# A change to a kernel

A Trainium2 kernel in raw Bass. Each change is traced through the code before it is run; then its result is given, and at the end why.

## The inputs

From the reference program:

~~~python
D_MODEL = 1024
BATCH = 1
SEQ = 512
DEPTH = 2
DEC_BATCH = 8
DEC_SEQ = 4
PAST_LEN = 2048
PAGE_SIZE = 128
N_EVEN = (DEPTH + 1) // 2
N_ODD = DEPTH // 2
HEAD_DIM = 64
A_HEADS = 8
A_KV_HEADS = 2
A_GROUP = A_HEADS // A_KV_HEADS
A_Q_W = A_HEADS * HEAD_DIM
A_KV_W = A_KV_HEADS * HEAD_DIM
WINDOW = 128
N_BUCKETS = 32
MAX_DISTANCE = 128
SG_GROUPS = 4
SG_GROUP_DIM = 128
SG_WIDTH = SG_GROUPS * SG_GROUP_DIM
CHUNK = 128
IN_EVEN = A_Q_W + 2 * A_KV_W + 2 * SG_WIDTH
MIX_EVEN = A_Q_W + SG_WIDTH
C_WIDTH = 512
CONV_WIDTH = 3
MLA_HEADS = 8
NOPE_DIM = 64
ROPE_DIM = 32
V_DIM = 64
Q_LORA = 768
KV_LORA = 256
ROPE_THETA = 10000.0
MLA_BLOCK = 128
IN_ODD = 3 * C_WIDTH + Q_LORA + KV_LORA + ROPE_DIM
MIX_ODD = C_WIDTH + MLA_HEADS * V_DIM
D_FF = 2816
EPS = 1e-6
NEG = -1e30
kernel_name = 'hybrid_swa_sgu_conv_mla_decoder_step'
~~~

The reference program's inputs, by name, type and shape:

~~~text
x_prompt: float32 [1, 512, 1024]
x_sample: float32 [8, 4, 1024]
cache_swa_k: float32 [1, 8, 128, 2, 64]
cache_swa_v: float32 [1, 8, 128, 2, 64]
state_conv: float32 [1, 8, 2, 512]
cache_mla_ckv: float32 [1, 160, 128, 256]
cache_mla_kpe: float32 [1, 160, 128, 32]
page_table: int32 [8, 16]
rel_bias: float32 [32, 8]
ffn1_norm: float32 [2, 1024]
ffn1_w_gate: float32 [2, 1024, 2816]
ffn1_w_up: float32 [2, 1024, 2816]
ffn1_w_down: float32 [2, 2816, 1024]
mix_norm: float32 [2, 1024]
ffn2_norm: float32 [2, 1024]
ffn2_w_gate: float32 [2, 1024, 2816]
ffn2_w_up: float32 [2, 1024, 2816]
ffn2_w_down: float32 [2, 2816, 1024]
even_w_in: float32 [1, 1024, 1792]
even_w_out: float32 [1, 1024, 1024]
attn_sinks: float32 [1, 8]
sgu_ln_g: float32 [1, 512]
sgu_ln_b: float32 [1, 512]
sgu_w: float32 [1, 4, 128, 128]
sgu_b: float32 [1, 4, 128]
odd_w_in: float32 [1, 1024, 2592]
odd_w_out: float32 [1, 1024, 1024]
conv_w: float32 [1, 3, 512]
mla_q_norm: float32 [1, 768]
mla_w_uq: float32 [1, 768, 768]
mla_kv_norm: float32 [1, 256]
mla_w_uk: float32 [1, 256, 8, 64]
mla_w_uv: float32 [1, 256, 8, 64]
final_norm: float32 [1024]
~~~

## The kernel

This version passes the check below. Parts that the changes do not touch are left out, as marked.

~~~python
from contextlib import ExitStack
import numpy as np
import concourse.bass as bass
from concourse import mybir
F32 = mybir.dt.float32
F32R = mybir.dt.float32r
I32 = mybir.dt.int32
ACT = mybir.ActivationFunctionType
ALU = mybir.AluOpType
AX = mybir.AxisListType.X
P = 128
D = 1024
SEQ = 512
DB, DS = 8, 4
NS = DB * DS
T = SEQ + NS
TH = T // 2
DT = D // P
D_FF = 2816
CHUNKS = 2
FT = D_FF // P // CHUNKS
# ... lines 22 to 24 left out
HEADS = 8
# ... lines 26 to 28 left out
BLOCKS = SEQ // WIN
SGW = 512
SGT = SGW // P
CT = 4
Q_LORA = 768
QT = Q_LORA // P
KV_LORA = 256
KT = KV_LORA // P
NOPE, ROPE, VD = 64, 32, 64
QK = NOPE + ROPE
PAGES = 16
PAGE = 128
N_POOL = 160
GROUPS = 2
GB = DB // GROUPS
# ... lines 44 to 51 stand in the diff
Q_TILE, K_TILE, V_TILE, U_TILE = 4, 8, 9, 10
ODD_IN = 3 * CT + QT + KT + 1
FFN_K = ([DT] * (2 * FT) + [FT] * DT) * CHUNKS
# ... lines 55 to 58 left out
START = dict(zip(("f0", "even", "f1", "f2", "odd", "f3"),
# ... lines 60 to 68 left out
def decoder_step(nc, d):
    ctx = ExitStack()
    with ctx:
        base = (nc.sbuf_base + 255) // 256 * 256
        top = [base]
        def at(name, shape, dt, offset):
            return nc.alloc_sbuf_tensor_at(name, shape, dt, offset=offset)
        def size(shape):
            return 4 * int(np.prod(shape[1:]))
# ... lines 78 to 82 left out
        region_h = top[0]
# ... lines 84 to 91 left out
        w_hi = [place(f"w_hi{s}", [P, FT * P], F32R) for s in range(2)]
        w_lo = [place(f"w_lo{s}", [P, FT * P], F32R) for s in range(2)]
        gate = place("gate", [P, T])
        silu = place("silu", [P, T])
        up = place("up", [P, T])
# ... lines 97 to 101 left out
        ident = place("ident", [P, P])
# ... lines 103 to 107 left out
        def region(start, end):
            cur = [start]
            def put(name, shape, dt=F32):
                t = at(name, shape, dt, cur[0])
                cur[0] += (size(shape) + 31) // 32 * 32
                assert cur[0] <= end, (name, cur[0], end)
                return t
            return put
        put = region(region_hid, end_hid)
        mix_hi = put("mix_hi", [P, DT, T], F32R)
        mix_lo = put("mix_lo", [P, DT, T], F32R)
        spare = region_hid + 2 * size([P, DT, T])
        put = region(spare, end_hid)
        k_cache = put("k_cache", [P, DB, WIN])
        v_cache = put("v_cache", [P, DB, P])
        put = region(region_e, end_e)
# ... lines 124 to 145 left out
        put = region(v_ln.manual_sbuf_range[0], end_e)
# ... lines 147 to 149 left out
        put = region(region_h, end_h)
# ... lines 151 to 157 left out
        put = region(region_hid, end_hid)
        q_bd = at("q_bd", [P, DB, NS], F32, spare + 2 * size([P, DB, WIN]))
        put = region(spare, end_hid)
        w_uk_t = put("w_uk_t", [NOPE, HEADS, KV_LORA])
        cos = put("cos", [P, T])
        sin = put("sin", [P, T])
        put = region(region_e, end_e)
# ... lines 165 to 167 left out
        ckv = put("ckv", [P, KT, T])
# ... lines 169 to 172 left out
        w_uk = put("w_uk", [P, KT, HEADS * NOPE])
        w_uv = put("w_uv", [P, KT, HEADS * VD])
# ... lines 175 to 178 left out
        causal_s = put("causal_s", [P, GROUPS, NS])
# ... lines 180 to 182 left out
        s_new = put("s_new", [P, GROUPS, NS])
# ... lines 184 to 192 left out
        p_n = put("p_n", [P, GROUPS, NS])
# ... lines 194 to 196 left out
        put = region(region_h, end_h)
        qk = put("qk", [P, HEADS, T + SEQ])
        qf, kf = qk[:, :, 0:T], qk[:, :, T:T + SEQ]
        o_acc = [put("o_acc0", [P, KV_LORA]), None]
        put = region(region_e, end_cq)
        v_mla = put("v_mla", [P, BLOCKS, HEADS * VD])
        p_mla = put("p_mla", [P, 10, P])
        p_mla_t = put("p_mla_t", [P, 10, P])
        KEYS, VALS = [QK, 4, 3, PAGE], [P, GB, KV_LORA]
# ... lines 206 to 226 stand in the diff
        acc = [ps[:, 2 * s:2 * s + 2, :] for s in range(2)]
        def sem(name):
            return ctx.enter_context(nc.semaphore(name))
        raw_landed = [sem(f"raw_landed{s}") for s in range(2)]
        w_hi_done = sem("w_hi_done")
        w_lo_done = sem("w_lo_done")
        panel_done = sem("panel_done")
        acc_read = sem("acc_read")
# ... lines 235 to 247 left out
        vals_landed = [sem(f"vals_landed{s}") for s in range(V_SLOTS)]
# ... lines 249 to 252 left out
        stored_conv = sem("stored_conv")
# ... lines 254 to 291 left out
        ckv_done = sem("ckv_done")
# ... lines 293 to 295 left out
        kf_done = sem("kf_done")
        vm_ready = sem("vm_ready")
        vm_done = sem("vm_done")
        mla_scored = sem("mla_scored")
        mla_max = sem("mla_max")
        mla_exp = sem("mla_exp")
        mla_prob = sem("mla_prob")
        mla_turned = sem("mla_turned")
        mla_copied = sem("mla_copied")
# ... lines 305 to 310 stand in the diff
        new_exp = sem("new_exp")
        scored = [sem(f"scored{b}") for b in range(GB)]
        s_max = sem("s_max")
# ... lines 314 to 316 left out
        s_added = sem("s_added")
        valued = [sem(f"valued{b}") for b in range(GB)]
# ... lines 319 to 325 left out
        def acc_of(slot, rows=P):
# ... lines 327 to 334 left out
        S_EVEN, S_ODD = START["even"], START["odd"]
        EVEN_OUT, ODD_UQ = S_EVEN + EVEN_IN, S_ODD + ODD_IN
        ODD_OUT = ODD_UQ + HEADS
# ... lines 338 to 342 left out
        CONV_PIECE, MLA_PIECE, MLA_S_PIECE = EVEN_PIECES, EVEN_PIECES + CT, EVEN_PIECES + CT + HEADS
        SWA_TILES, SGU_TILES = list(range(GROUP)), list(range(GROUP, DT))
        CONV_TILES, MLA_TILES = list(range(CT)), list(range(CT, DT))
        TURN_ORDER = [(j, i) for j in range(BLOCKS) for i in range(j, BLOCKS)]
        BY_LENGTH = list(reversed(range(BLOCKS)))
        MLA_BANK = {3: (0, 0), 2: (1, 0), 1: (2, 0), 0: (2, 2 * P)}
        def mla_scores(i, k0=0):
            bank, at0 = MLA_BANK[i]
# ... lines 351 to 356 stand in the diff
            return GROUPS + r + 1
        EVEN_LOADS = 16 * (1 + 4 + 7 + 4)
        ODD_LOADS = 16 * (7 + 1)
        def panel_cols(n):
            return PANEL_K[n] * P
        def page_numbers(eng, at):
            return nc.values_load_multi_w_load_instructions(table[0:1, at:at + 4], engines=(eng.engine,), min_val=0, max_val=N_POOL - 1)[1]
# ... lines 364 to 371 stand in the diff
                before = u - K_SLOTS
                eng.wait_ge(scored[before % GB], scored_after(before // GB))
            for i, page in enumerate(page_numbers(eng, 4 * u)):
# ... lines 375 to 397 stand in the diff
        def _(sp):
            def load_panel(n, slot, cols, src, first=False):
                if not first:
                    sp.wait_ge(w_lo_done, n - 1)
                sp.dma_start(raw[slot][:, 0:cols], src).then_inc(raw_landed[slot], 16)
# ... lines 403 to 414 left out
            def load_matrix(start, w, first=0, end=None):
                for t in range(first, w.shape[0] if end is None else end):
                    load_panel(start + t, (start + t) % 2, panel_cols(start + t), w[t])
            for t, name in ((gains, "gains"), (eps, "eps")):
                sp.dma_start(t[:], d[name]).then_inc(gains_landed, 16)
            for c in range(DT // X_PIECE):
# ... lines 421 to 423 left out
                sp.dma_start(x[:, piece, :], d["xT"][:, piece, :]).then_inc(x_landed[c], 16)
            load_ffn(START["f0"], d["gu1"], d["down1"], 0, first=True)
            load_matrix(S_EVEN, d["even_in"])
            sp.dma_start(d["o_kc"], d["k_nat"][:, DS:WIN]).then_inc(copied, 16)
            sp.dma_start(d["o_vc"], d["v_nat"][:, DS:WIN]).then_inc(copied, 16)
            load_matrix(EVEN_OUT, d["even_out"])
# ... lines 430 to 438 stand in the diff
                sp.wait_ge(valued[b], GROUPS * (PAGES + 1))
            load_matrix(ODD_OUT, d["odd_out"], 2)
            load_ffn(START["f3"], d["gu2"], d["down2"], 1)
            for t in range(DT):
                sp.wait_ge(y_done, t + 1)
                sp.dma_start(d["o_y"][:, t, :], y[:, t, :]).then_inc(stored, 16)
            sp.wait_ge(stored, 16 * DT)
            sp.wait_ge(copied, 32)
            sp.wait_ge(stored_even, 16 * 5)
            sp.wait_ge(stored_conv, 16 * 2)
            sp.wait_ge(stored_odd, 16 * 2)
        @block.tensor
        def _(pe):
            def panel(n, slot, rhs_hi, rhs_lo, tiles, wait_input=None, m=P, begin=True, end=True, token_halves=(0, 1), stop=None):
                if begin:
                    pe.wait_ge(w_lo_done, n + 1)
                    if not (isinstance(n, int) and n < 2):
                        pe.wait_ge(acc_read, n - 1)
# ... lines 457 to 465 left out
                if end:
                    last.then_inc(panel_done, 1)
# ... lines 468 to 516 left out
            def turn_g(tt):
                rows = P if tt < BLOCKS else NS
# ... lines 519 to 638 left out
            def nope_keys(p):
                if p >= 2:
                    pe.wait_ge(kf_done, 2 * p - 1)
                for c in range(KT):
                    last = pe.matmul(ps[:, 4 + p % 2, :], w_uk[:, c, p * P:(p + 1) * P], ckv[:, c, 0:SEQ],
# ... lines 644 to 655 stand in the diff
                if h == 0:
                    pe.wait_ge(kf_done, HEADS + 1)
                    pe.wait_ge(q_done, HEADS)
                for k in range(first, end):
# ... lines 660 to 662 left out
                    pe.matmul(mla_scores(i), qf[0:QK, h, i * P:(i + 1) * P], kf[0:QK, h, 0:(i + 1) * P],
                              start=True, stop=True).then_inc(mla_scored, 1)
            def mla_turn(h, k):
                if k == 0:
# ... lines 667 to 679 stand in the diff
                for j in range(BLOCKS):
                    s = TURN_ORDER.index((j, j))
                    pe.wait_ge(mla_copied, 3 * h + (s + BLOCKS - j - 1) // 4 + 1)
                    last = pe.matmul(ps[r:r + VD, 4, j * P:SEQ], v_mla[:, j, h * VD:(h + 1) * VD], p_mla_t[:, s:s + BLOCKS - j, :],
# ... lines 684 to 731 stand in the diff
                        if j == 0:
                            pe.wait_ge(keys_landed[u % K_SLOTS], 64 * (u // K_SLOTS + 1))
                        q = NS * b
                        last = pe.matmul(ps[q:q + NS, 5, :], qa[0:QK, j, g * GB + b, :], keys[u % K_SLOTS][:, :, j, :],
                                         start=(j == 0), stop=(j == 2))
                        if j == 2:
                            last.then_inc(scored[b], 1)
# ... lines 739 to 745 stand in the diff
                    pe.wait_ge(o_lat_done, 1)
                for k in range(4):
                    last = pe.transpose(ps[:, 6, k * P:(k + 1) * P], p_s[:, k * PAGE:(k + 1) * PAGE], ident[:])
                last.then_inc(s_turned, 1)
            def value_row(r):
                pe.wait_ge(s_copied, r + 1)
# ... lines 752 to 761 stand in the diff
                pe.wait_ge(s_copied, min(ROWS * (g + 1) + 1, ALL_ROWS))
                for c in range(KT):
                    last = pe.transpose(ps[:, 6, c * P:(c + 1) * P], o_acc[g][:, c * P:(c + 1) * P], ident[:])
                last.then_inc(o_turned, 1)
            def out_begin(t):
                n = ODD_OUT + t
                pe.wait_ge(mix_done, MLA_PIECE + HEADS)
                panel(n, n % 2, mix_hi, mix_lo, CONV_TILES, end=False)
                panel(n, n % 2, mix_hi, mix_lo, MLA_TILES, begin=False, end=False, token_halves=(0,), stop=True)
            def attend():
                for h in range(HEADS):
                    mla_turn(h, 0)
# ... lines 774 to 788 stand in the diff
                out_begin(0)
                value_row(ALL_ROWS - 1)
# ... lines 791 to 800 left out
            def odd():
# ... lines 802 to 811 left out
                for h in range(HEADS):
                    n = ODD_UQ + h
# ... lines 814 to 816 left out
                    if h == 0:
                        pe.wait_ge(rms_done, stat(4) + 1)
                        stats(sumsq_steps(4) + QT + KT)
# ... lines 820 to 837 stand in the diff
            ffn(*FFNS[0])
            even()
# ... lines 840 to 845 left out
        def _(act):
            def split_hi(n, slot, cols):
                act.wait_ge(raw_landed[slot], 8 * (n - slot) + 16)
                if not (isinstance(n, int) and n < 2):
                    act.wait_ge(panel_done, n - 1)
                act.activation(w_hi[slot][:, 0:cols], raw[slot][:, 0:cols], ACT.Copy).then_inc(w_hi_done, 1)
# ... lines 852 to 863 left out
            def ffn(start, f, norm):
                for c in range(CHUNKS):
                    n0 = start + c * (2 * FT + DT)
                    h0 = (f * CHUNKS + c) * FT
                    def tile(i, cols):
                        split_hi(n0 + 2 * i + 2, n0 % 2, cols)
                        act.wait_ge(acc_read, n0 + 2 * i + 1)
                        act.activation(silu[:], gate[:], ACT.Silu).then_inc(silu_done, 1)
                        split_hi(n0 + 2 * i + 3, (n0 + 1) % 2, cols)
                        act.wait_ge(prod_ready, h0 + i + 1)
                        act.activation(tile_of(hid_hi, i), prod[:], ACT.Copy).then_inc(hid_hi_done, 1)
# ... lines 875 to 880 left out
                    def final_input(m):
                        if c == CHUNKS - 1 and norm + 1 < N_NORMS - 1:
                            act.wait_ge(acc_read, n1 + m + 1)
# ... lines 884 to 891 left out
            def mixer_out(start, norm):
                for m in range(DT):
                    split_next(start + m)
                    act.wait_ge(acc_read, start + m + 1)
                    input_hi(norm + 1, m)
            def mix_upper(out, src, ready, count):
                act.wait_ge(ready, count)
                act.activation(out, src, ACT.Copy).then_inc(mix_hi_done, 1)
# ... lines 900 to 921 left out
            def even():
                for t in range(EVEN_IN):
# ... lines 924 to 927 left out
                    if t < SGT or t >= U_TILE:
                        act.wait_ge(acc_read, n + 1)
# ... lines 930 to 939 left out
                act.activation(v_tok[:].rearrange("p n c -> p (n c)"), ps[:, 4, :], ACT.Copy).then_inc(v_tok_done, 1)
                act.activation(v_new[:].rearrange("p (a b) c -> p a (b c)", a=2), ps[0:DS, 5:7, :], ACT.Copy).then_inc(v_tok_done, 1)
# ... lines 942 to 952 left out
                act.activation(prob_st[:].rearrange("p g r -> p (g r)"), ps[:, 4, 0:2 * P], ACT.Copy).then_inc(swa_copied, 1)
                act.activation(prob_st2[:].rearrange("p g r -> p (g r)"), ps[0:DS, 5, 0:2 * P], ACT.Copy).then_inc(swa_copied, 1)
# ... lines 955 to 962 left out
            def odd():
                for t in range(ODD_IN):
# ... lines 965 to 972 left out
                    if CQ0 <= n < CKV0:
                        c = n - CQ0
                        act.wait_ge(acc_read, n + 1)
                        act.activation(cq_hi[:, c, :], (prod if c % 2 else silu)[:], ACT.Copy, scale=q_gain[:, c:c + 1]).then_inc(cq_hi_done, 1)
                for h in range(HEADS):
# ... lines 978 to 980 left out
                    if h == 1:
                        act.wait_ge(kpe_done, 1)
                        for hh in range(HEADS):
                            last = act.activation(kf[NOPE:QK, hh, :], kpe[NOPE:QK, 0:SEQ], ACT.Copy)
                        last.then_inc(kf_done, 1)
                for h in range(HEADS):
                    act.wait_ge(kf_ready, h // 2 + 1)
                    r = NOPE * (h % 2)
# ... lines 989 to 1015 stand in the diff
                        for b in range(GB):
                            act.wait_ge(valued[b], valued_after(r - 1))
                    else:
                        act.wait_ge(stored_conv, 32)
                    act.activation(p_st[:].rearrange("p j r -> p (j r)"), ps[:, 6, :], ACT.Copy).then_inc(s_copied, 1)
                def row_exp(r):
                    g, c = r // ROWS, r % ROWS + 1
# ... lines 1023 to 1028 left out
                for h in range(HEADS):
                    if h:
                        act.wait_ge(mla_out, h)
                    for c in range(3):
                        act.wait_ge(mla_turned, 3 * h + c + 1)
# ... lines 1034 to 1039 stand in the diff
                        row_copy(h - 1)
                    r = VD * (h % 2)
                    mix_upper(mix_hi[r:r + VD, CT + h // 2, 0:SEQ], ps[r:r + VD, 4, :], mla_out, h + 1)
                    row_exp(h)
                row_copy(ALL_ROWS - 1)
                mix_upper(mix_hi[:, CT:2 * CT, SEQ:T], ps[:, 4, 0:CT * NS].rearrange("p (h t) -> p h t", h=CT), s_out, 1)
                mixer_out(ODD_OUT, 4)
# ... lines 1047 to 1064 left out
        def _(dve):
            steps = [0]
            def link(ins):
                steps[0] += 1
                ins.then_inc(step, 1)
                dve.wait_ge(step, steps[0])
            def split_lo(n, slot, cols):
                dve.wait_ge(w_hi_done, n + 1)
                dve.tensor_tensor(w_lo[slot][:, 0:cols], raw[slot][:, 0:cols], w_hi[slot][:, 0:cols].bitcast(F32),
                                  ALU.subtract).then_inc(w_lo_done, 1)
# ... lines 1075 to 1081 left out
            def scaled(n, out, by, rows=P):
                dve.wait_ge(panel_done, n + 1)
                dve.tensor_tensor(halves(out), acc_of(n % 2, rows), halves(by), ALU.mult).then_inc(acc_read, 1)
# ... lines 1085 to 1088 left out
            def add_to_x(n, slot, m, factor):
                dve.wait_ge(panel_done, n + 1)
                xm = halves(tile_of(x, m))
                dve.scalar_tensor_tensor(out=xm, in0=acc_of(slot), scalar=factor, in1=xm, op0=ALU.mult, op1=ALU.add)\
                   .then_inc(acc_read, 1)
            def mix_lower(piece, out, src, hi):
                dve.wait_ge(mix_hi_done, piece + 1)
                dve.tensor_tensor(out, src, hi.bitcast(F32), ALU.subtract).then_inc(mix_done, 1)
            def ffn(start, f, norm):
                for c in range(CHUNKS):
                    n0 = start + c * (2 * FT + DT)
                    h0 = (f * CHUNKS + c) * FT
                    def tile(i, cols):
                        dve.wait_ge(panel_done, n0 + 2 * i + 1)
# ... lines 1103 to 1138 left out
            def turned_g(tt):
                rows = P if tt < BLOCKS else NS
# ... lines 1141 to 1149 left out
            def normed_g(tt):
                rows = P if tt < BLOCKS else NS
# ... lines 1152 to 1290 left out
            def mla_maxima(h):
                masked, found = {}, {}
                for k in range(BLOCKS + 2):
                    if k < BLOCKS:
                        i = BY_LENGTH[k]
                        diag = mla_scores(i, i)
                        dve.wait_ge(mla_scored, BLOCKS * h + blocks_ready(k))
# ... lines 1298 to 1318 left out
            def mla_lower(h):
                r = VD * (h % 2)
                mix_lower(MLA_PIECE + h, mix_lo[r:r + VD, CT + h // 2, 0:SEQ], ps[r:r + VD, 4, :], mix_hi[r:r + VD, CT + h // 2, 0:SEQ])
# ... lines 1322 to 1328 stand in the diff
                for b in range(GB):
# ... lines 1330 to 1336 stand in the diff
                for b in range(GB):
                    dve.wait_ge(scored[b], scored_after(r))
                link(dve.tensor_reduce(s_mx[:, g, c - 1:c], ps[:, 5, :], AX, ALU.max))
                link(dve.tensor_tensor(s_m[:, g, c:c + 1], s_mx[:, g, c - 1:c], s_m[:, g, c - 1:c], ALU.max))
                dve.tensor_scalar(s_nmx[:, g, c:c + 1], s_m[:, g, c:c + 1], -MLA_SCALE, None, ALU.mult).then_inc(s_max, 1)
            def row_add(r):
                g, c = r // ROWS, r % ROWS + 1
                o, l, al = o_acc[g][:], s_l[:, g:g + 1], s_al[:, g, c:c + 1]
                for b in range(GB):
                    dve.wait_ge(valued[b], valued_after(r))
                dve.wait_ge(s_added, r + 1)
                dve.scalar_tensor_tensor(out=l, in0=l, scalar=al, in1=s_sum[:, g, c:c + 1], op0=ALU.mult, op1=ALU.add)
                dve.scalar_tensor_tensor(out=o, in0=o, scalar=al, in1=ps[:, 7, 0:KV_LORA], op0=ALU.mult, op1=ALU.add).then_inc(s_added, 1)
                if c == ROWS:
                    dve.wait_ge(s_added, r + 2)
# ... lines 1352 to 1359 left out
            def odd():
                for t in range(ODD_IN):
# ... lines 1362 to 1368 left out
                    if t < 3 * CT:
                        scaled(n, (gate, up, silu)[t % 3][:], rinv[:])
                        split_next(n)
                        dve.wait_ge(acc_read, n + 1)
# ... lines 1373 to 1379 left out
                    elif n < CKV0:
# ... lines 1381 to 1387 left out
                        dve.wait_ge(acc_read, n + 1)
                        dve.scalar_tensor_tensor(out=cq_lo[:, c, :], in0=buf[:], scalar=q_gain[:, c:c + 1], in1=cq_hi[:, c, :].bitcast(F32),
                                                 op0=ALU.mult, op1=ALU.subtract).then_inc(cq_done, 1)
                    else:
# ... lines 1392 to 1395 left out
                        if n == KPE:
                            dve.wait_ge(spare_landed, 48)
                            dve.wait_ge(square_done, sumsq_steps(4) + QT)
                            dve.wait_ge(acc_read, n + 1)
                            rope(kpe).then_inc(kpe_done, 1)
                for h in range(HEADS):
# ... lines 1402 to 1409 left out
                    dve.wait_ge(panel_done, n + 1)
                    dve.tensor_tensor(halves(qf[0:QK, h, :]), acc_of(n % 2, QK), halves(gate[0:QK, :]), ALU.mult)
                    dve.tensor_tensor(halves(silu[NOPE:QK, :]), ps[QK:P, 2 * (n % 2):2 * (n % 2) + 2, 0:TH], halves(sin[QK:P, :]), ALU.mult)\
                       .then_inc(acc_read, 1)
                    split_next(n)
                    dve.wait_ge(acc_read, n + 1)
                    dve.tensor_tensor(qf[NOPE:QK, h, :], qf[NOPE:QK, h, :], silu[NOPE:QK, :], ALU.add).then_inc(q_done, 1)
                    if h == 1:
                        invert(stat(4) + 2, up)
                    if h == 2:
                        dve.wait_ge(square_done, sumsq_steps(4) + QT + KT)
# ... lines 1421 to 1443 stand in the diff
                    if h:
                        row_add(h - 1)
                    if h == ROWS + 1:
# ... lines 1447 to 1449 left out
                mix_lower(MLA_S_PIECE, mix_lo[:, CT:2 * CT, SEQ:T], ps[:, 4, 0:CT * NS].rearrange("p (h t) -> p h t", h=CT), mix_hi[:, CT:2 * CT, SEQ:T])
# ... lines 1451 to 1472 left out
            dve.wait_ge(acc_read, N_PANELS)
            dve.tensor_tensor(up[:], x[:, DT - 1, :], x[:, DT - 1, :], ALU.mult).then_inc(others_added, 1)
# ... lines 1475 to 1479 left out
        def _(pool):
            def add_square(k, src, first):
                pool.tensor_tensor(sumsq[:] if first else square[:], src, src, ALU.mult).then_inc(square_done, 1)
# ... lines 1483 to 1485 left out
                else:
                    pool.tensor_tensor(sumsq[:], sumsq[:], square[:], ALU.add).then_inc(sumsq_step, 1)
            def x_squares(k0, n1, tiles=DT):
                pool.wait_ge(acc_read, n1 + 1)
                add_square(k0, x[:, 0, :], True)
                with pool.Fori(1, tiles) as m:
                    pool.wait_ge(acc_read, n1 + m + 1)
# ... lines 1493 to 1511 left out
            pool.dma_start(bias[:], bass.AP(dist.tensor, P - 1, [[3 * WIN - 1, P], [row, HEADS], [1, 2 * WIN]])).then_inc(even_landed, 16)
# ... lines 1513 to 1515 left out
            for t, name in ((sgu_w, "sgu_w"), (sgu_ws, "sgu_ws"), (sgu_b, "sgu_b"), (sgu_bs, "sgu_bs"), (ln_g, "ln_g"), (ln_b, "ln_b"),
                            (sink, "sink")):
                src = d[name] if name not in ("ln_g", "ln_b", "sink") else d[name].partition_broadcast(P)
                pool.dma_start(t[:], src).then_inc(even_landed, 16)
# ... lines 1520 to 1527 left out
            pool.wait_ge(panel_done, S_EVEN)
            for t, name in ((k_cache, "k_cache"), (v_cache, "v_cache")):
                pool.dma_start(t[:], d[name]).then_inc(cache_landed, 16)
            pool.wait_ge(acc_read, EVEN_OUT)
# ... lines 1532 to 1539 left out
            for t, name in ((w_uk, "w_uk"), (w_uv, "w_uv"), (conv_w, "conv_w"), (q_gain, "q_gain"), (kv_gain, "kv_gain"),
                            (causal, "causal"), (causal_s, "causal_s")):
# ... lines 1542 to 1544 left out
            x_squares(sumsq_steps(2), ffn_end(START["f1"]))
            x_squares(sumsq_steps(3), ffn_end(START["f2"]))
# ... lines 1547 to 1552 stand in the diff
                if c:
                    pool.wait_ge(sumsq_step, k)
                add_square(k, (prod if c % 2 else silu)[:], c == 0)
            for c in range(KT):
                k = sumsq_steps(4) + QT + c
                pool.wait_ge(acc_read, CKV0 + c + 1)
# ... lines 1559 to 1562 left out
                add_square(k, ckv[:, c, :], c == 0)
            pool.dma_start(d["o_convp"], conv_z[:, :, SEQ:SEQ + 2]).then_inc(stored_conv, 16)
            pool.dma_start(d["o_convs"], conv_zs[:]).then_inc(stored_conv, 16)
            pool.wait_ge(ckv_done, KT)
# ... lines 1567 to 1573 stand in the diff
def rope_tables():
    half = ROPE // 2
    pos = np.concatenate([np.arange(SEQ), np.tile(PAGES * PAGE + np.arange(DS), DB)]).astype(np.float32)
# ... lines 1577 to 1668 left out
def results(o):
    y = o["o_y"].transpose(2, 1, 0).reshape(T, D)
    heads = (2, HD)
    def window(cached, new):
        new = new.T.reshape(DB, DS, P)
        return np.concatenate([cached, new], 1).reshape(1, DB, WIN, *heads)
    ckv = o["o_ckv"].transpose(2, 1, 0).reshape(T, KV_LORA)
# ... lines 1676 to 1695 left out
~~~

## The check

Each version is built for the chip and then run in the instruction-level simulator with its race detector on. The run must end, and the outputs must be finite and agree with the reference within bounds. A version can fail by a data race, a semaphore race, a deadlock, NaN or inf, wrong values, a read of memory that it has not written, or a refusal by the build. The simulator fills memory that was never written with NaN and refuses most reads of bytes that still belong to an earlier tile. The race detector takes semaphore waits and drains, with what follows from them, as order. Queue order serves between TensorE's matmuls and transposes, except in the row-tile case below; on another engine it does not order a compute instruction's write after an earlier compute instruction's read, whatever the distance. It also counts as data races, when nothing orders them, two engines on one PSUM bank and 32-partition quadrant, reads included; two matmuls from different row tiles of one tiling mode into one bank and quadrant; and two Pool instructions in which different Q7 cores both read or both write the same 16 partitions, the cores being counted from each operand's start partition. A wait on an engine's compute instruction covers its earlier compute instructions. Most reads of SBUF or PSUM bytes last written under another tensor's name are refused, padding included.

## Change 1, to the kernel above

~~~diff
--- before.py
+++ after.py
@@ -44,8 +44,8 @@
 ROWS = PAGES // 4
 ALL_ROWS = GROUPS * ROWS
 K_SLOTS = 6
-V_SLOTS = 8
-HEAD_SLOTS = 4
+V_SLOTS = 12
+HEAD_SLOTS = 6
 MLA_SCALE = float(QK) ** -0.5
 SWA_SCALE = float(HD) ** -0.5
 EVEN_IN = 14
@@ -206,21 +206,25 @@
         keys, vals = [None] * K_SLOTS, [None] * V_SLOTS
         keys[3] = put("keys3", KEYS)
         ckv_new = put("ckv_new", [NS, KV_LORA])
-        put = region(gate.manual_sbuf_range[0], ident.manual_sbuf_range[0])
-        keys[0], keys[1], vals[0] = put("keys0", KEYS), put("keys1", KEYS), put("vals0", VALS)
-        o_acc[1] = put("o_acc1", [P, KV_LORA])
+        vals[2] = at("vals2", VALS, F32, gate.manual_sbuf_range[0])
+        put = region(up.manual_sbuf_range[0], ident.manual_sbuf_range[0])
+        keys[0], keys[1] = put("keys0", KEYS), put("keys1", KEYS)
+        o_acc[1] = at("o_acc1", [P, KV_LORA], F32, w_hi[0].manual_sbuf_range[0] + size([P, D]))
+        for s, t in enumerate((mix_hi, mix_lo)):
+            vals[s] = at(f"vals{s}", VALS, F32, t.manual_sbuf_range[0] + (CT + 2) * size([P, T]))
         put = region(conv_z.manual_sbuf_range[0], conv_z.manual_sbuf_range[0] + size([P, CT, SEQ + 2]))
         keys[2] = put("keys2", KEYS)
         p_st = put("p_st", [P, 4, P])
         put = region(spare, end_hid)
         keys[4], keys[5] = put("keys4", KEYS), put("keys5", KEYS)
         put = region(raw[0].manual_sbuf_range[0], w_hi[0].manual_sbuf_range[0])
-        vals[1], vals[2] = put("vals1", VALS), put("vals2", VALS)
+        vals[3], vals[4] = put("vals3", VALS), put("vals4", VALS)
         p_s = put("p_s", [P, 4 * PAGE])
         p_st2 = put("p_st2", [NS, GROUPS, P])
-        vals[3] = at("vals3", VALS, F32, w_uk.manual_sbuf_range[0])
+        qt = at("qt", [P, 2, KV_LORA], F32, p_mla_t.manual_sbuf_range[0])
+        vals[5] = at("vals5", VALS, F32, w_uk.manual_sbuf_range[0])
         for h in range(HEAD_SLOTS):
-            vals[4 + h] = at(f"vals{4 + h}", VALS, F32, region_h + h * size([P, T + SEQ]))
+            vals[6 + h] = at(f"vals{6 + h}", VALS, F32, region_h + h * size([P, T + SEQ]))
         y = at("y", [P, DT, T], F32, region_e)
         ps = ctx.enter_context(nc.psum_tensor("ps", [P, 8, 512], F32))
         ps_flat = ps[:].rearrange("p b c -> p (b c)")
@@ -305,6 +309,8 @@
         mla_out = sem("mla_out")
         qa_ready = sem("qa_ready")
         qa_done = sem("qa_done")
+        absorbed = sem("absorbed")
+        absorb_copied = sem("absorb_copied")
         new_turned = sem("new_turned")
         new_copied = sem("new_copied")
         new_max = sem("new_max")
@@ -351,6 +357,14 @@
             return ps[:, bank, at0 + k0 * P:at0 + (i + 1) * P]
         def blocks_ready(k):
             return k + 1 if k < 2 else BLOCKS
+        VAL_HOME = []
+        for u in range(GROUPS * PAGES):
+            home = u % 10
+            if home < 2 and u >= 2 * 10:
+                home += 10
+            VAL_HOME.append(home)
+        def uses_before(u):
+            return VAL_HOME[:u].count(VAL_HOME[u])
         def valued_after(r):
             return GROUPS + 4 * (r + 1)
         def scored_after(r):
@@ -364,8 +378,11 @@
         def load_keys(eng, u):
             if u == 0:
                 eng.wait_ge(table_landed, 16)
+                eng.wait_ge(ckv_done, KT)
+            if u == 2:
+                eng.wait_ge(stored_conv, 32)
+            if u == 3:
                 eng.wait_ge(q_done, HEADS)
-                eng.wait_ge(stored_conv, 32)
             if u == 4:
                 eng.wait_ge(qa_done, 1)
             if u >= K_SLOTS:
@@ -375,23 +392,26 @@
                 eng.dma_start(keys[u % K_SLOTS][:, i], d["pool_kt"][bass.ds(page, 1)].rearrange("a p j c -> (a p) j c"))\
                    .then_inc(keys_landed[u % K_SLOTS], 16)
         def load_vals(eng, u):
+            home = VAL_HOME[u]
             if u == 0:
                 eng.wait_ge(table_landed, 16)
+                eng.wait_ge(panel_done, S_ODD)
+            if u == 2:
                 eng.wait_ge(q_done, HEADS)
-            if u == 1:
+            if u == 3:
                 eng.wait_ge(w_lo_done, ODD_OUT + 2)
-            if u == 3:
+            if u == 5:
                 eng.wait_ge(kf_ready, HEADS // 2)
-            if 4 <= u < 4 + HEAD_SLOTS:
+            if uses_before(u) == 0 and home >= 6:
                 eng.wait_ge(qa_done, 1)
-                eng.wait_ge(mla_scored, BLOCKS * (u - 3))
-            if u >= V_SLOTS:
-                before = u - V_SLOTS
+                eng.wait_ge(mla_scored, BLOCKS * (home - 5))
+            if uses_before(u):
+                before = max(v for v in range(u) if VAL_HOME[v] == home)
                 for b in range(GB):
                     eng.wait_ge(valued[b], GROUPS + before + 1)
             for b, page in enumerate(page_numbers(eng, DB * PAGES + 4 * u)):
-                eng.dma_start(vals[u % V_SLOTS][:, b], d["pool_v"][bass.ds(page, 1)].rearrange("a p c -> (a p) c"))\
-                   .then_inc(vals_landed[u % V_SLOTS], 16)
+                eng.dma_start(vals[home][:, b], d["pool_v"][bass.ds(page, 1)].rearrange("a p c -> (a p) c"))\
+                   .then_inc(vals_landed[home], 16)
         late_square = (up, prod, gate, silu, rms)
         block = ctx.enter_context(nc.Block())
         @block.sync
@@ -430,9 +450,16 @@
             load_ffn(START["f1"], d["gu2"], d["down2"], 0)
             load_ffn(START["f2"], d["gu1"], d["down1"], 1)
             load_matrix(S_ODD, d["odd_in"])
-            load_matrix(ODD_UQ, d["w_uq"])
-            load_matrix(ODD_OUT, d["odd_out"], 0, 2)
-            for u in range(GROUPS * ROWS * GB):
+            load_matrix(ODD_UQ, d["w_uq"], 0, 6)
+            load_keys(sp, 0)
+            load_matrix(ODD_UQ, d["w_uq"], 6, 7)
+            load_keys(sp, 1)
+            load_matrix(ODD_UQ, d["w_uq"], 7)
+            load_keys(sp, 2)
+            load_matrix(ODD_OUT, d["odd_out"], 0, 1)
+            load_keys(sp, 3)
+            load_matrix(ODD_OUT, d["odd_out"], 1, 2)
+            for u in range(4, GROUPS * ROWS * GB):
                 load_keys(sp, u)
             for b in range(GB):
                 sp.wait_ge(scored[b], GROUPS * (ROWS + 1))
@@ -644,12 +671,11 @@
                                      start=(c == 0), stop=(c == KT - 1))
                 last.then_inc(kf_ready, 1)
             def mla_values_of(j):
-                if j == 1:
-                    pe.wait_ge(qa_done, 1)
+                pe.wait_ge(kf_done, HEADS + 1)
                 if j >= 2:
                     pe.wait_ge(vm_done, j - 1)
                 for c in range(KT):
-                    last = pe.matmul(ps[:, 7 - j % 2, :], ckv[:, c, j * P:(j + 1) * P], w_uv[:, c, :],
+                    last = pe.matmul(ps[:, 4 + j % 2, :], ckv[:, c, j * P:(j + 1) * P], w_uv[:, c, :],
                                      start=(c == 0), stop=(c == KT - 1))
                 last.then_inc(vm_ready, 1)
             def mla_score(h, first=0, end=BLOCKS):
@@ -667,13 +693,14 @@
                     pe.wait_ge(mla_prob, BLOCKS * (h + 1))
                 if 3 * h + k:
                     pe.wait_ge(mla_copied, 3 * h + k)
+                else:
+                    pe.wait_ge(qa_done, 1)
                 for n, (j, i) in enumerate(TURN_ORDER[4 * k:4 * k + 4]):
                     last = pe.transpose(ps[:, 3, n * P:(n + 1) * P], p_mla[:, i * (i + 1) // 2 + j, :], ident[:])
                 last.then_inc(mla_turned, 1)
             def mla_values(h):
                 if h == 0:
                     pe.wait_ge(vm_done, BLOCKS)
-                    pe.wait_ge(new_copied, 1)
                 if h >= 2:
                     pe.wait_ge(mix_done, MLA_PIECE + h - 1)
                 r = VD * (h % 2)
@@ -684,48 +711,50 @@
                                      start=(j == 0), stop=(j == BLOCKS - 1))
                 last.then_inc(mla_out, 1)
             def absorb():
-                pe.wait_ge(kf_done, HEADS + 1)
                 pe.wait_ge(q_done, HEADS)
                 for h in range(HEADS):
-                    q_h = qf[0:NOPE, h, SEQ:T]
+                    q = NS * (h % 4)
+                    pe.matmul(ps[q:q + NS, 6 + h // 4, 0:KV_LORA], qf[0:NOPE, h, SEQ:T], w_uk_t[:, h, :], start=True, stop=True)\
+                      .then_inc(absorbed, 1)
+            def absorb_turn():
+                pe.wait_ge(absorb_copied, 2)
+                for g in range(2):
                     for j in range(2):
-                        pe.matmul(ps[0:QK, 4, (j * HEADS + h) * NS:(j * HEADS + h + 1) * NS], w_uk_t[:, h, j * QK:(j + 1) * QK], q_h,
-                                  start=True, stop=True)
-                    pe.matmul(ps[0:NOPE, 5, h * NS:(h + 1) * NS], w_uk_t[:, h, 2 * QK:KV_LORA], q_h, start=True, stop=True)
+                        pe.transpose(ps[0:QK, 3, (2 * j + g) * P:(2 * j + g + 1) * P], qt[:, g, j * QK:(j + 1) * QK], ident[:])
+                    pe.transpose(ps[0:NOPE, 6, g * P:(g + 1) * P], qt[:, g, 2 * QK:KV_LORA], ident[:])
                     for c in range(KT):
-                        last = pe.matmul(ps[:, 6, (c * HEADS + h) * NS:(c * HEADS + h + 1) * NS], w_uk_t[:, h, c * P:(c + 1) * P], q_h,
-                                         start=True, stop=True)
+                        last = pe.transpose(ps[:, 7, (2 * c + g) * P:(2 * c + g + 1) * P], qt[:, g, c * P:(c + 1) * P], ident[:])
                 last.then_inc(qa_ready, 1)
             def turn_new():
                 pe.wait_ge(qa_done, 1)
                 for c in range(KT):
-                    last = pe.transpose(ps[0:NS, 4, c * P:(c + 1) * P], ckv[:, c, SEQ:T], ident[:])
+                    last = pe.transpose(ps[0:NS, 6, c * P:(c + 1) * P], ckv[:, c, SEQ:T], ident[:])
                 last.then_inc(new_turned, 1)
             def score_new():
                 for g in range(GROUPS):
                     for b in range(GB):
                         q, bb = NS * b, g * GB + b
-                        new = ps[q:q + NS, 5, g * NS:(g + 1) * NS]
+                        new = ps[q:q + NS, 7, g * NS:(g + 1) * NS]
                         for k in range(KT):
                             pe.matmul(new, qa_new[:, k, bb, :], ckv[:, k, SEQ:T], start=(k == 0), stop=False)
                         pe.matmul(new, qa[NOPE:QK, 2, bb, :], kpe[NOPE:QK, SEQ:T], start=False, stop=True).then_inc(scored[b], 1)
             def turn_new_probs():
                 pe.wait_ge(new_exp, GROUPS)
                 for g in range(GROUPS):
-                    last = pe.transpose(ps[0:NS, 5, g * P:(g + 1) * P], p_n[:, g, :], ident[:])
+                    last = pe.transpose(ps[0:NS, 7, g * P:(g + 1) * P], p_n[:, g, :], ident[:])
                 last.then_inc(new_turned, 1)
             def new_values():
                 pe.wait_ge(new_copied, 2)
                 for g in range(GROUPS):
                     for b in range(GB):
                         q = NS * b
-                        pe.matmul(ps[q:q + NS, 5, g * KV_LORA:(g + 1) * KV_LORA], p_st2[:, g, q:q + NS], ckv_new[:], start=True, stop=True)                          .then_inc(valued[b], 1)
+                        pe.matmul(ps[q:q + NS, 7, g * KV_LORA:(g + 1) * KV_LORA], p_st2[:, g, q:q + NS], ckv_new[:], start=True, stop=True)                          .then_inc(valued[b], 1)
             def score_row(r):
                 g, c = divmod(r, ROWS)
                 if r:
                     pe.wait_ge(s_exp, r)
                 else:
-                    pe.wait_ge(s_added, 1)
+                    pe.wait_ge(vm_done, BLOCKS)
                 for j in range(3):
                     for b in range(GB):
                         u = r * GB + b
@@ -739,7 +768,7 @@
             def turn_row(r):
                 pe.wait_ge(s_exp, r + 1)
                 if r == 0:
-                    pe.wait_ge(vm_done, BLOCKS)
+                    pe.wait_ge(new_copied, 1)
                 else:
                     pe.wait_ge(s_copied, r)
                 if r == ROWS + 1:
@@ -752,10 +781,10 @@
                 pe.wait_ge(s_added, r + 1)
                 for k in range(4):
                     u = 4 * r + k
-                    pe.wait_ge(vals_landed[u % V_SLOTS], 64 * (u // V_SLOTS + 1))
+                    pe.wait_ge(vals_landed[VAL_HOME[u]], 64 * (uses_before(u) + 1))
                     for b in range(GB):
                         q = NS * b
-                        pe.matmul(ps[q:q + NS, 7, 0:KV_LORA], p_st[:, k, q:q + NS], vals[u % V_SLOTS][:, b, :],
+                        pe.matmul(ps[q:q + NS, 7, 0:KV_LORA], p_st[:, k, q:q + NS], vals[VAL_HOME[u]][:, b, :],
                                   start=(k == 0), stop=(k == 3)).then_inc(valued[b], 1)
             def turn_latents(g):
                 pe.wait_ge(o_tok_done, g + 1)
@@ -774,15 +803,19 @@
                     if h + 1 < HEADS:
                         mla_score(h + 1, 0, 1)
                     mla_turn(h, 1)
+                    if h == 0:
+                        turn_new_probs()
                     if h + 1 < HEADS:
                         mla_score(h + 1, 1)
                     mla_turn(h, 2)
+                    if h == 0:
+                        new_values()
                     if h:
                         turn_row(h - 1)
                     score_row(h)
-                    mla_values(h)
                     if h:
                         value_row(h - 1)
+                    mla_values(h)
                     if h == ROWS + 1:
                         turn_latents(0)
                 turn_row(ALL_ROWS - 1)
@@ -820,18 +853,15 @@
                 pe.wait_ge(ckv_done, KT)
                 nope_keys(0)
                 nope_keys(1)
+                absorb()
                 nope_keys(2)
                 nope_keys(3)
                 mla_score(0)
-                absorb()
-                mla_values_of(0)
+                absorb_turn()
+                for j in range(BLOCKS):
+                    mla_values_of(j)
                 turn_new()
                 score_new()
-                mla_values_of(1)
-                mla_values_of(2)
-                turn_new_probs()
-                mla_values_of(3)
-                new_values()
                 attend()
                 sample_out()
                 mixer_out(ODD_OUT, CONV_TILES, MLA_TILES, EVEN_PIECES + ODD_PIECES, token_halves=(1,))
@@ -989,27 +1019,22 @@
                     act.activation(kf[0:NOPE, h, :], ps[r:r + NOPE, 4 + h // 2 % 2, :], ACT.Copy).then_inc(kf_done, 1)
                 def values_of(j):
                     act.wait_ge(vm_ready, j + 1)
-                    act.activation(v_mla[:, j, :], ps[:, 7 - j % 2, :], ACT.Copy).then_inc(vm_done, 1)
+                    act.activation(v_mla[:, j, :], ps[:, 4 + j % 2, :], ACT.Copy).then_inc(vm_done, 1)
                 def exps(h):
                     for k, i in enumerate(BY_LENGTH):
                         act.wait_ge(mla_max, BLOCKS * h + blocks_ready(k))
                         s = i * (i + 1) // 2
                         act.activation(p_mla[:, s:s + i + 1, :].rearrange("p j k -> p (j k)"), mla_scores(i), ACT.Exp,
                                        bias=nmx[:, i:i + 1], scale=MLA_SCALE, accum_out=sm[:, i:i + 1]).then_inc(mla_exp, 1)
-                values_of(0)
                 exps(0)
+                for j in range(BLOCKS):
+                    values_of(j)
                 act.wait_ge(new_turned, 1)
-                act.activation(ckv_new[:], ps[0:NS, 4, 0:KV_LORA], ACT.Copy).then_inc(new_copied, 1)
-                values_of(1)
+                act.activation(ckv_new[:], ps[0:NS, 6, 0:KV_LORA], ACT.Copy).then_inc(new_copied, 1)
                 act.wait_ge(new_max, 1)
                 for g in range(GROUPS):
                     act.activation(p_n[:, g, :], s_new[:, g, :], ACT.Exp, bias=s_nmx[:, g, 0:1], scale=MLA_SCALE,
                                    accum_out=s_sum[:, g, 0:1]).then_inc(new_exp, 1)
-                values_of(2)
-                act.wait_ge(new_turned, 2)
-                act.wait_ge(w_lo_done, ODD_OUT + 2)
-                act.activation(p_st2[:].rearrange("p g r -> p (g r)"), ps[0:NS, 5, 0:GROUPS * P], ACT.Copy).then_inc(new_copied, 1)
-                values_of(3)
                 def row_copy(r):
                     act.wait_ge(s_turned, r + 1)
                     if r:
@@ -1034,6 +1059,10 @@
                         n = min(4, len(TURN_ORDER) - 4 * c)
                         act.activation(p_mla_t[:, 4 * c:4 * c + n, :].rearrange("p s q -> p (s q)"), ps[:, 3, 0:n * P], ACT.Copy)\
                            .then_inc(mla_copied, 1)
+                        if h == 0 and c == 1:
+                            act.wait_ge(new_turned, 2)
+                            act.wait_ge(w_lo_done, ODD_OUT + 2)
+                            act.activation(p_st2[:].rearrange("p g r -> p (g r)"), ps[0:NS, 7, 0:GROUPS * P], ACT.Copy).then_inc(new_copied, 1)
                     if h + 1 < HEADS:
                         exps(h + 1)
                     if h:
@@ -1322,7 +1351,7 @@
             def new_maxima():
                 for b in range(GB):
                     dve.wait_ge(scored[b], GROUPS)
-                link(dve.tensor_tensor(s_new[:], ps[:, 5, 0:GROUPS * NS].rearrange("p (g k) -> p g k", g=GROUPS), causal_s[:], ALU.add))
+                link(dve.tensor_tensor(s_new[:], ps[:, 7, 0:GROUPS * NS].rearrange("p (g k) -> p g k", g=GROUPS), causal_s[:], ALU.add))
                 link(dve.tensor_reduce(s_m[:, :, 0], s_new[:], AX, ALU.max))
                 dve.tensor_scalar(s_nmx[:, :, 0], s_m[:, :, 0], -MLA_SCALE, None, ALU.mult).then_inc(new_max, 1)
             def new_add():
@@ -1330,7 +1359,7 @@
                     dve.wait_ge(valued[b], GROUPS)
                 link(dve.tensor_copy(s_l[:], s_sum[:, :, 0]))
                 for g in range(GROUPS):
-                    last = dve.tensor_copy(o_acc[g][:], ps[:, 5, g * KV_LORA:(g + 1) * KV_LORA])
+                    last = dve.tensor_copy(o_acc[g][:], ps[:, 7, g * KV_LORA:(g + 1) * KV_LORA])
                 last.then_inc(s_added, 1)
             def row_maximum(r):
                 g, c = r // ROWS, r % ROWS + 1
@@ -1421,23 +1450,29 @@
                         for c in range(KT):
                             dve.scalar_tensor_tensor(out=ckv[:, c, :], in0=ckv[:, c, :], scalar=kv_gain[:, c:c + 1], in1=up[:],
                                                      op0=ALU.mult, op1=ALU.mult).then_inc(ckv_done, 1)
+                dve.wait_ge(absorbed, HEADS)
+                dve.wait_ge(acc_read, ODD_OUT)
+                for g in range(2):
+                    dve.tensor_copy(qt[:, g, :], ps[:, 6 + g, 0:KV_LORA]).then_inc(absorb_copied, 1)
                 mla_maxima(0)
                 dve.wait_ge(qa_ready, 1)
                 for j in range(3):
                     rows = QK if j < 2 else NOPE
-                    src = ps[0:rows, 4, j * HEADS * NS:(j + 1) * HEADS * NS] if j < 2 else ps[0:rows, 5, 0:HEADS * NS]
+                    src = ps[0:rows, 3, j * HEADS * NS:(j + 1) * HEADS * NS] if j < 2 else ps[0:rows, 6, 0:HEADS * NS]
                     dve.tensor_copy(qa[0:rows, j].rearrange("p b (h t) -> p b h t", h=HEADS), src.rearrange("p (h b t) -> p b h t", h=HEADS, b=DB))
                 for c in range(KT):
                     dve.tensor_copy(qa_new[:, c].rearrange("p b (h t) -> p b h t", h=HEADS),
-                                    ps[:, 6, c * HEADS * NS:(c + 1) * HEADS * NS].rearrange("p (h b t) -> p b h t", h=HEADS, b=DB))
+                                    ps[:, 7, c * HEADS * NS:(c + 1) * HEADS * NS].rearrange("p (h b t) -> p b h t", h=HEADS, b=DB))
                 dve.tensor_copy(qa[NOPE:QK, 2].rearrange("p b (h t) -> p b h t", h=HEADS),
                                 qf[NOPE:QK, :, SEQ:T].rearrange("p h (b t) -> p b h t", b=DB)).then_inc(qa_done, 1)
                 new_maxima()
                 mla_normalise(0)
-                new_add()
                 for h in range(HEADS):
                     if h + 1 < HEADS:
                         mla_maxima(h + 1)
+                    if h == 0:
+                        new_add()
+                    if h + 1 < HEADS:
                         mla_normalise(h + 1)
                     row_maximum(h)
                     mla_lower(h)
@@ -1547,6 +1582,8 @@
             pool.wait_ge(panel_done, S_ODD)
             for t, name in ((w_uk_t, "w_uk_t"), (cos, "cos"), (sin, "sin")):
                 pool.dma_start(t[:], d[name]).then_inc(spare_landed, 16)
+            load_vals(pool, 0)
+            load_vals(pool, 1)
             for c in range(QT):
                 k = sumsq_steps(4) + c
                 pool.wait_ge(acc_read, CQ0 + c + 1)
@@ -1567,7 +1604,7 @@
             pool.dma_start(d["o_ckv"], ckv[:]).then_inc(stored_odd, 16)
             pool.wait_ge(kpe_done, 1)
             pool.dma_start(d["o_kpe"], kpe[NOPE:QK, :]).then_inc(stored_odd, 16)
-            for u in range(GROUPS * PAGES):
+            for u in range(2, GROUPS * PAGES):
                 load_vals(pool, u)
             x_squares(sumsq_steps(4) + QT + KT, ODD_OUT)
             x_squares(sumsq_steps(5), ffn_end(START["f3"]), DT - 1)
~~~

### Trace

1. Hunks in order.
 - Constants: `V_SLOTS` 8 to 12, `HEAD_SLOTS` 4 to 6.
 - SBUF: `vals2` on gate/silu; `keys0`, `keys1` from `up`; `o_acc1` in the tail of `w_hi[0]`; `vals0`, `vals1` in tiles 6 and 7 of `mix_hi`, `mix_lo`; `vals3`, `vals4` on raw; `qt` on `p_mla_t`; `vals5` on `w_uk`; `vals6..11` on head buffers.
 - Semaphores `absorbed`, `absorb_copied` are new.
 - `VAL_HOME`, `uses_before` give the value slots.
 - `load_keys`: u=0 waits `ckv_done`, u=2 `stored_conv`, u=3 `q_done`. `load_vals` gets waits by home.
 - SP: key loads 0 to 3 are placed among the `w_uq` and `odd_out` panel loads.
 - PE: `mla_values_of` moves to banks 4/5, absorb to 6/7 with transposes to 3, 6, 7; new-token work to 6/7; `attend` and `odd` are reordered.
 - ACT: `values_of`, `ckv_new`, `p_st2` are moved.
 - DVE: copies into `qt`, banks 3/6/7, `new_add` moved into the head loop.
 - Pool: `load_vals` 0 and 1 moved ahead of the squares.

2. Do the new homes fit? `VALS` is 4*256*4 = 4096 bytes; two tiles of `[P, T]` are 4352, so `vals0`, `vals1`, `vals2` fit. `w_hi[0]` has 5632 bytes; `o_acc1` takes 4096 to 5120. Odd panels write at most 1024 columns, bytes 0 to 4096, so no overlap there. Keys take 6144 bytes each. The old region held 2*6144+4096+1024 = 17408 from `gate`; the new use ends at 4352+12288 = 16640. It fits. Space is closed.

3. Slot reuse in the mix tiles: homes 0 and 1 serve u=0, 10 and u=1, 11; u=20 and 21 go to homes 10 and 11. Uses 10 and 11 belong to row 2, whose `value_row(2)` PE issues at h=3. `mix_upper` for h=4, the first writer of tile 6, waits `mla_out` 5, whose matmul follows on PE. Ordered. The first loads wait `panel_done, S_ODD`, after every earlier panel reading that region.

4. Is the early load of `keys0` over `up` ordered? It waits `ckv_done, KT`, the DVE operations that read `up` last. The readers of `prod` and the square buffers precede it through waits. The names on lines 97 to 101 are left out, so the exact map is not shown.

5. Does the SP stream, now mixing panels with key loads, keep moving? `load_matrix(ODD_UQ, d["w_uq"], 0, 6)` ends with panel ODD_UQ+5, which waits `w_lo_done` >= ODD_UQ+4, the split of ODD_UQ+3. If `split_next(n)` splits panel n+2, that is done at head 1. Then `load_keys(sp, 0)` waits `ckv_done` 2, given at head 2 after the split of ODD_UQ+4, which is already loaded. It passes. Panels +6 and +7 wait on the splits of +4 and +5 and follow. `load_keys(sp, 2)` needs `stored_conv` 32 from Pool, which needs `acc_read` up to the ckv panels only. No cycle so far.

6. The bodies of `split_next` are left out, so is n+2 certain? `split_hi` of panel n waits `panel_done, n - 1`, meaning panel n-2 has finished, and the FFN writes `split_hi(n0 + 2 * i + 2, ...)` beside tile panel n0+2i. Further, ACT writes `p_st2` in attention after `act.wait_ge(w_lo_done, ODD_OUT + 2)`, so panel ODD_OUT+1 must be split before attention ends. DVE's code from the head loop to attention is printed in the diff, and contains no split call after the last head. Hence head 7's `split_next(n)`, n = ODD_UQ+7 = ODD_OUT-1, splits ODD_OUT+1. An n+1 reading would leave that wait unmet even before the change. The index is settled.

7. Now the last stretch of SP:
 `load_matrix(ODD_OUT, d["odd_out"], 0, 1)`, `load_keys(sp, 3)`, `load_matrix(ODD_OUT, d["odd_out"], 1, 2)`.
 Load of ODD_OUT waits `w_lo_done` ODD_OUT-1, the split of ODD_UQ+6; fine. Then u=3 executes `eng.wait_ge(q_done, HEADS)`, value 8. Panel ODD_OUT+1 is issued only after that.

8. Who gives the eighth `q_done`? DVE at h=7, in order: the multiply by `gate`, the `silu` multiply with `acc_read`, `split_next(n)`, `dve.wait_ge(acc_read, n + 1)`, then the add with `.then_inc(q_done, 1)`. Before it, q_done stands at 7.

9. Can that split pass? `split_lo` runs `dve.wait_ge(w_hi_done, n + 1)` with n = ODD_OUT+1, so it needs `w_hi_done` ODD_OUT+2. ACT's `split_hi` for that panel first runs `act.wait_ge(raw_landed[slot], 8 * (n - slot) + 16)`. That count includes the DMA of ODD_OUT+1, because each panel of one slot adds 16. SP has not issued it. The cycle is: SP waits q_done 8; DVE waits w_hi_done; ACT waits raw_landed; raw_landed waits SP. `raw` loads come only from SP's `load_panel`. In the old order both panels were loaded before any key load, so the same `q_done` wait for u=0 was harmless.

10. Could another engine supply q_done? The only printed increment is DVE's one per head, and PE's own `pe.wait_ge(q_done, HEADS)` takes 8 as the total. No way out appears.

11. Remaining places, briefly. PE's `absorb` waits q_done 8 and so never runs; the `qt`, bank 3, 6 and 7 changes lie behind the stop. `qt` has 2048 bytes on `p_mla_t` of 5120, and `absorb_turn` precedes the first ACT write there through `qa_done` and the first `mla_turn`. `score_row(0)` now waits `vm_done, BLOCKS` for bank 5, which ACT's last values copy clears. `absorb`'s matmuls into banks 6 and 7 go to different partition quadrants by head. None of these is reached.

12. Weighing: early key and value loads look ordered by printed lines, and no race certain before head 7 was found. The four-way wait cycle at head 7 holds on every schedule, since all its links are program order plus semaphore counts. The forecast is that the run stops with SP, DVE and ACT waiting on one another: a deadlock.

Verdict before the run: it deadlocks (chance of passing: 4 in 100).

### Result

The version deadlocked.

~~~text
DeadlockException: Deadlock detected!
simulate(): machine quiescent with 42 timeline(s) still parked — deadlock:
  core 0 I-11239: parked on SemWait { wait: SyncWait { sync_type: semaphore, id: 100, ant_name: Some("raw_landed0"), wait_mode: sem_ge_imm, wait_value: Some(1872), wait_reg: None }, receive_overhead_ns: 4 }
  core 0 I-13104: parked on SemWait { wait: SyncWait { sync_type: semaphore, id: 102, ant_name: Some("w_hi_done"), wait_mode: sem_ge_imm, wait_value: Some(233), wait_reg: None }, receive_overhead_ns: 7 }
  core 0 I-14219: parked on SemWait { wait: SyncWait { sync_type: semaphore, id: 183, ant_name: Some("q_done"), wait_mode: sem_ge_imm, wait_value: Some(8), wait_reg: None }, receive_overhead_ns: 8 }
  core 0 I-806: parked on SemWait { wait: SyncWait { sync_type: semaphore, id: 183, ant_name: Some("q_done"), wait_mode: sem_ge_imm, wait_value: Some(8), wait_reg: None }, receive_overhead_ns: 0 }
  core 0 I-8251: parked on SemWait { wait: SyncWait { sync_type: semaphore, id: 183, ant_name: Some("q_done"), wait_mode: sem_ge_imm, wait_value: Some(8), wait_reg: None }, receive_overhead_ns: 29 }
[cut]
~~~

## Trying a fix

Steps 7 to 9 found this. `ODD_OUT` is 231, so `raw_landed0` 1872 = 8 * 232 + 16 is ACT's wait for panel 232, `w_hi_done` 233 is DVE's wait for it, and among the waits for `q_done` 8 is SP's ahead of `load_keys(sp, 3)`. The message is cut. The panel's load must come first.

~~~diff
--- before.py
+++ after.py
@@ -457,7 +457,6 @@
             load_matrix(ODD_UQ, d["w_uq"], 7)
             load_keys(sp, 2)
-            load_matrix(ODD_OUT, d["odd_out"], 0, 1)
+            load_matrix(ODD_OUT, d["odd_out"], 0, 2)
             load_keys(sp, 3)
-            load_matrix(ODD_OUT, d["odd_out"], 1, 2)
             for u in range(4, GROUPS * ROWS * GB):
                 load_keys(sp, u)
~~~

Panel `ODD_OUT + 1` now waits only for `w_lo_done` `ODD_OUT`, given in head 5, so head 7's split can finish and the eighth `q_done` follows. Key loads 0 to 2 stay early, and no count or space changes. The first run never reached the `qt` transposes, the moved banks or the larger value ring. Their printed waits look complete, but overlaps with buffers on left-out lines could still race. Chance of passing: 80 in 100.

The patched version passed the check.

The run confirms that issuing panel `ODD_OUT + 1` before the `q_done` wait is a cure. It proves no single hunk alone, and the patched version was not run on a chip. "waits only for `w_lo_done` `ODD_OUT`" is false: SP still waits in `load_keys(sp, 2)` first. The wait for `q_done` stands inside `load_keys(sp, 3)`, before its DMAs, not ahead of that call. "never reached" the larger value ring is too broad, as `load_vals` 0 and 1 precede Pool's `q_done` wait. Only key load 3's place between the panels is lost.

## Why change 1 failed

The rule comes from the code: an engine's queue must not wait for a count that needs a load still behind it in that queue. Before the change, both `odd_out` panels preceded every key load, so the wait for `q_done` held nothing back that DVE needed.

A chip would hang too: the Trainium skill's page on debugging hangs lists unsatisfiable semaphore waits as a cause.

The trace in hindsight. Step 9 decided it, closing the ring begun in step 7. False words:
- Step 12, "four-way wait cycle": three waits, SP on `q_done`, DVE on `w_hi_done`, ACT on `raw_landed`.
- Step 5, Pool "needs `acc_read` up to the ckv panels only": printed Pool code also waits `sumsq_step`, `panel_done` and `table_landed`. The hidden lines of that stream stay unread.
- Step 6, DVE's code "is printed in the diff": `mla_normalise` and part of `mla_maxima`, which that code calls, are left out.

Step 5 assumed `split_next` to split n + 2, and step 6 inferred it from printed waits, as its bodies are left out. The failing run's counts bear it out. Step 4 also rested on left-out lines. The patched version keeps the other changes and passes in the simulator.

To carry over. When loads are interleaved into one DMA-issuing queue, check each new wait there against the loads still behind it: if the awaited count depends, through other engines, on one of those loads, the program stops.
